# A change to a kernel

A Trainium2 kernel in raw Bass. Each change is traced through the code before it is run; then its result is given, and at the end why.

## The inputs

From the reference program:

~~~python
D_MODEL = 1024
BATCH = 1
SEQ = 256
DEPTH = 2
GRID_W = 64
D_GROUP = 256
N_GROUPS = 4
D_MIX = N_GROUPS * D_GROUP
HEAD_DIM = 64
CONV_A_WIDTH = 31
CONV_B_WIDTH = 3
SWA_Q_HEADS = D_GROUP // HEAD_DIM
SWA_KV_HEADS = 2
SWA_WINDOW = 128
SWA_BLOCK = 128
NA_HEADS = D_GROUP // HEAD_DIM
NA_KH_MAX = 8
NA_KW = 16
ROPE_THETA = 10000.0
EPS = 1e-6
NEG_INF = -1e30
SPLIT_SIZES = (
    D_GROUP, D_GROUP, D_GROUP,
    D_GROUP, D_GROUP, D_GROUP, D_GROUP,
    SWA_Q_HEADS * HEAD_DIM, SWA_KV_HEADS * HEAD_DIM,
    SWA_KV_HEADS * HEAD_DIM, D_GROUP,
    NA_HEADS * HEAD_DIM, NA_HEADS * HEAD_DIM,
    NA_HEADS * HEAD_DIM, D_GROUP,
)
D_IN = sum(SPLIT_SIZES)
D_MIX_2 = D_MODEL
FOX_WIDTH = D_MIX_2 // 4
DIL_WIDTH = D_MIX_2 // 4
HGRN_WIDTH = D_MIX_2 // 2
FOX_HEADS = FOX_WIDTH // HEAD_DIM
DIL_HEADS = DIL_WIDTH // HEAD_DIM
HGRN_EXPAND = 128
HGRN_HEADS = HGRN_WIDTH // HGRN_EXPAND
HGRN_VDIM = HGRN_WIDTH // HGRN_HEADS
HGRN_FDIM = HGRN_HEADS * HGRN_EXPAND
def setup_inputs(seed=0):
    out = dict(first_inputs(seed))
    for name, value in second_inputs(seed + 1).items():
        if name != "x":
            out[name + "_2"] = value
    return out
def setup_inputs(seed=0):
    import zlib
    import numpy as np
    out = dict(_drawn_inputs(seed))
    spreads = {}
    factors = {'conv_a_b': 4.641,
     'ln_a_g': 3.039,
     'ln_a_b': 8.0,
     'swa_sink': 8.0,
     'na_rpb': 5.955,
     'ffn1_norm_2': 4.644,
     'mix_norm_2': 4.104,
     'hgrn_lower_bounds_2': 31.968,
     'hgrn_out_norm_2': 22.678,
     'ffn2_norm_2': 5.581,
     'final_norm_2': 8.283}
    for name, (base, spread) in spreads.items():
        noise = np.random.default_rng([zlib.crc32(name.encode()), seed]).standard_normal(out[name].shape)
        drawn = base * np.exp(spread * noise) if base else spread * noise
        out[name] = jnp.asarray(drawn.astype(out[name].dtype))
    for name, factor in factors.items():
        out[name] = (out[name] * factor).astype(out[name].dtype)
    return out
~~~

## The kernel

This version passes the check below. Parts that the changes do not touch are left out, as marked.

~~~python
from contextlib import ExitStack
import numpy as np
import concourse.bass as bass
from concourse import mybir
F32 = mybir.dt.float32
F32R = mybir.dt.float32r
I32 = mybir.dt.int32
ACT = mybir.ActivationFunctionType
ALU = mybir.AluOpType
P = 128
TOKENS = 256
D = 1024
NCOL = 512
FF = 2816
NFF = FF // 256
NFT = FF // P
EPS = 1e-6
NEG = -1e30
TPU = 2
NR = 5
NS = 6
# ... lines 22 to 44 left out
def constants():
# ... lines 46 to 58 left out
    mult = ((d >= 0) & (d <= 128)).astype(np.int64) + ((d >= 0) & (d % 4 == 0)) + ((d >= 0) & (d % 16 == 0))
# ... lines 60 to 69 left out
    put("negh", np.full((P, 16), -0.5))
# ... lines 71 to 97 left out
UNIT = TPU * NCOL
START = tuple(sum(TILES[p] for p, _ in PHASES[:n]) for n in range(len(PHASES) + 1))
NTILES = START[-1]
NUNITS = NTILES // TPU
SPLIT_UNITS = 3
FUSED = PHASES.index(("f1", 0))
# ... lines 104 to 109 stand in the diff
MISC = {
    "b1": ("sum", "gate", "cq", "ck", "dq", "dk", "sC0a", "sC0b", "sD0a", "sD0b", "tC00", "tC01", "vC0", "sC1a", "sC1b",
           "tD00", "tD01", "vD0", "sD1a", "sD1b", "tC10", "tC11", "vC1", "tD10", "tD11", "vD1", "yC", "yD", "conv",
           "bx", "yA", "bz"),
    "f": ("sum", "rbc"),
    "mix": ("lb0", "lb1", "ff", "sum", "cum", "qk0", "qk1", "qk2", "qk3", "fq0", "fq1", "fk0", "fk1",
# ... lines 116 to 120 left out
def bank_plan():
    plan, count, pair, turn = {}, [0] * 8, 0, 0
    def use(n, name, bank):
        plan[n, name] = bank, count[bank]
        count[bank] += 1
    for n, (kind, _) in enumerate(PHASES):
        for c in range(7 if kind in ("b1", "mix") else NFF):
            for t in range(2):
                use(n, ("in", c, t), 2 * pair + t)
# ... lines 130 to 135 stand in the diff
        if n == FUSED:
            names = names + ("gfx",)
        for name in names:
            use(n, name, 4 + turn % 4)
            turn += 1
    for name in ("sum", "last"):
        use(END, name, 4 + turn % 4)
        turn += 1
    return plan
def pieces(u):
    return TPU * min(u, SPLIT_UNITS) + max(u - SPLIT_UNITS, 0)
def piece_of(tile):
    u, j = divmod(tile, TPU)
    return pieces(u) + (j if u < SPLIT_UNITS else 0) + 1
def level_view(ap, n):
    return ap.rearrange("p (b s i) -> p b s i", s=2, i=n)
APART = ((64, slice(0, 64)), (32, slice(0, 32)), (32, slice(64, 96)))
def apart_slot(n, keys):
    return slice(0, 64) if n == 64 else slice(64 + keys.start // 2, 96 + keys.start // 2)
def program(nc, x_in, w_in, par_in, cst_in, lev_in, msk_in, pos_in, rpb_in, lng_in, lnb_in, out):
    ctx = ExitStack()
    def sb(name, shape, dt=F32, where=None):
        return (where or ctx).enter_context(nc.sbuf_tensor("s_" + name, shape, dt))
# ... lines 159 to 171 stand in the diff
    msk = sb("msk", [P, 5, 64], I32)
    cosd = sb("cosd", [P, 2, 8])
    sind = sb("sind", [P, 2, 8])
    lbc = sb("lbc", [P, 2, 2, 4])
    ffw = sb("ffw", [P, 2 * 64 + 120], F32R)
# ... lines 177 to 185 left out
    pb = [ctx.enter_context(nc.psum_tensor(f"pb{b}", [P, NCOL], F32)) for b in range(8)]
    junk = sb("junk", [P, 2, P], mybir.dt.bfloat16)
    sq = sb("sq", [P, 2, NCOL])
    ssum = sb("ssum", [P, TOKENS])
    rbc = sb("rbc", [P, 2, TOKENS])
    arena = ExitStack()
    hh = sb("hh", [P, NFT, TOKENS], F32R, arena)
    hl = sb("hl", [P, NFT, TOKENS], F32R, arena)
# ... lines 194 to 266 left out
    sums_at = (ssum[:, :], rbc[:, 1, :])
# ... lines 268 to 278 left out
    ld_gain, ld_par, ld_cst, ld_first = sem("ld_gain"), sem("ld_par"), sem("ld_cst"), sem("ld_first")
    ld_x = [sem(f"ld_x{q}") for q in range(4)]
    ld_w = [sem(f"ld_w{i}") for i in range(NR)]
    ld_ln, ld_nab, ld_lev, ld_late, st_out = sem("ld_ln"), sem("ld_nab"), sem("ld_lev"), sem("ld_late"), sem("st_out")
    main_done = sem("main_done")
    filled = {b: sem(f"filled{b}") for b in range(4, 8)}
    emptied = [sem(f"emptied{b}") for b in range(8)]
# ... lines 286 to 291 stand in the diff
    pads_done, nab_done, sig_done, conv_done = sem("pads_done"), sem("nab_done"), sem("sig_done"), sem("conv_done")
    bn_done, lnr_done, affine_done, act_a_done = sem("bn_done"), sem("lnr_done"), sem("affine_done"), sem("act_a_done")
    ya_done, cv_done, dv_done, rope_done = sem("ya_done"), sem("cv_done"), sem("dv_done"), sem("rope_done")
    yh_done, gate_c_done, gate_d_done = sem("yh_done"), sem("gate_c_done"), sem("gate_d_done")
    bcx_done, bconv_done, bsilu_done, yb_done = sem("bcx_done"), sem("bconv_done"), sem("bsilu_done"), sem("yb_done")
    sink_done, den_done = sem("sink_done"), sem("den_done")
    low_s = {a: sem("low_s" + a) for a in "CDFL"}
    exp_s = {a: sem("exp_s" + a) for a in "CDFL"}
    rec_s = {a: sem("rec_s" + a) for a in "CDFL"}
    lb_step, lb_exp, lb_done = sem("lb_step"), sem("lb_exp"), sem("lb_done")
    ffw_high, ffw_done, turn_step, turn_sin = sem("ffw_high"), sem("ffw_done"), sem("turn_step"), sem("turn_sin")
    am_zero, ones_done = sem("am_zero"), sem("ones_done")
# ... lines 304 to 310 stand in the diff
        return 2 * tile + t + 1
    def projected(n, c, t):
        return half(START[n] + 8 * c + 7, t)
    def out_done(n, q):
        return half(START[n] + (88 + 11 * q + 10 if PHASES[n][0] in ("f1", "f2") else 56 + 8 + 2 * q + 1), 1)
    def bank(n, name):
        return plan[n, name][0]
    def psum(n, name):
        return pb[plan[n, name][0]]
    def full(n, name):
        b, before = plan[n, name]
        return filled[b], before + 1
    def fill(n, name):
        return filled[plan[n, name][0]], 1
    def gone(n, name):
        b, before = plan[n, name]
        return emptied[b], before + 1
# ... lines 328 to 335 left out
    def sum_count(n, kind):
        return sq_item(n, 2 if n == END else 3, kind) + 1
    def rms_count(n):
        return n + 1 + (6 if n >= FUSED else 0)
# ... lines 340 to 348 left out
    def flat(ap):
        return ap.rearrange("p a b -> p (a b)")
# ... lines 351 to 353 left out
        return TOKENS if a in "CD" else P * (t + 1)
# ... lines 355 to 361 left out
    def pe_program(pe):
        at = [0]
        def claim(n, name):
            b, before = plan[n, name]
            if before:
                pe.wait_ge(emptied[b], before)
            return pb[b]
        def project_tokens(n, tile, c, k):
            u, j = divmod(tile, TPU)
            s = u % NS
            hi, lo = (w[:, s, NCOL * j:NCOL * (j + 1)] for w in (wh, wl))
            if j == 0 or u < SPLIT_UNITS:
                pe.wait_ge(low_done, piece_of(tile))
            if c == 0:
                pe.wait_ge(xl_done, x_parts(n) + k + 1)
            for t in range(2):
                ts = slice(P * t, P * (t + 1))
                o = (claim(n, ("in", c, t)) if k == 0 else psum(n, ("in", c, t)))[:, :]
                pe.matmul(o, xh[:, k, ts], hi, start=k == 0, stop=False)
                pe.matmul(o, xh[:, k, ts], lo, start=False, stop=False)
                pe.matmul(o, xl[:, k, ts], hi, start=False, stop=k == 7).then_inc(main_done, 1)
        def project_features(n, tile, c, k):
            u, j = divmod(tile, TPU)
            s = u % NS
            if j == 0 or u < SPLIT_UNITS:
                pe.wait_ge(low_done, piece_of(tile))
            if c == 0:
                pe.wait_ge(xl_done, x_parts(n) + k + 1)
            for i in range(2):
                o2 = claim(n, ("in", c, i)) if k == 0 else psum(n, ("in", c, i))
                for v in range(2):
                    w = slice(NCOL * j + P * (2 * i + v), NCOL * j + P * (2 * i + v + 1))
                    o = o2[:, TOKENS * v:TOKENS * (v + 1)]
                    pe.matmul(o, wh[:, s, w], xh[:, k, :], start=k == v == 0, stop=False, skip_group_check=True)
                    pe.matmul(o, wh[:, s, w], xl[:, k, :], start=False, stop=False, skip_group_check=True)
                    r = pe.matmul(o, wl[:, s, w], xh[:, k, :], start=False, stop=k == 7, skip_group_check=True)
                r.then_inc(main_done, 1)
        def project_out(n, tile, q, pair, first, last):
            u, j = divmod(tile, TPU)
            s = u % NS
            if j == 0:
                pe.wait_ge(low_done, piece_of(tile))
            o2 = claim(n, ("out", q)) if first else psum(n, ("out", q))
            for m, (ah, al) in enumerate(pair):
                for v in range(2):
                    w = slice(NCOL * j + TOKENS * m + P * v, NCOL * j + TOKENS * m + P * (v + 1))
                    o = o2[:, TOKENS * v:TOKENS * (v + 1)]
                    pe.matmul(o, wh[:, s, w], ah, start=first and m == v == 0, stop=False, skip_group_check=True)
# ... lines 410 to 415 stand in the diff
            ks = Y_ORDER[kind][4 * g + 2 * m:4 * g + 2 * m + 2]
            if q == 0:
                if kind == "b1" and ks[0] == 2:
                    pe.wait_ge(yb_done, l + 1)
                elif kind == "b1":
                    pe.wait_ge(*gone(n, {0: "yA", 4: "yC", 6: "yD"}[ks[0]]))
                else:
                    pe.wait_ge(*gone(n, {0: "yF", 2: "yL", 4: "g0", 6: "g1"}[ks[0]]))
            parts = y1 if kind == "b1" else (y2r if ks[0] > 3 else y2)
            project_out(n, tile, q, [tuple(p[:, k % (8 if kind == "b1" else 4), :] for p in parts) for k in ks],
                        g == m == 0, g == m == 1)
        def out_of_feed(n, tile, i):
# ... lines 428 to 434 stand in the diff
                tile = at[0]
                i = tile - START[n]
                if kind in ("b1", "mix"):
                    if i < 56:
                        project_tokens(n, tile, i // 8, i % 8)
# ... lines 440 to 446 left out
        def turn(o, src, last):
            r = pe.transpose(o, src, ident)
            if last is not None:
                r.then_inc(*last)
        def norm_sums(n, kinds):
            ones = cview("ones", 2)
            pe.wait_ge(sum_done, sum_count(n, kinds - 1))
            o = claim(n, "sum")
            if n == 0:
                pe.wait_ge(ld_cst, 16)
            for kind in range(kinds):
                for t in range(2):
                    c = 4 * kind + 2 * t
                    r = pe.matmul(o[:, c:c + 2], sums_at[kind][:, P * t:P * (t + 1)], ones, start=c == 0, stop=n != END,
                                  skip_group_check=True)
            if n != END:
                r.then_inc(*fill(n, "sum"))
        def spread(n, name, row, ready):
            pe.wait_ge(rms_step, ready)
            o = claim(n, name)
            for t in range(2):
                turn(o[:, P * t:P * (t + 1)], rs[:, row, t:t + 1].to_broadcast([P, P]), fill(n, name) if t else None)
        def score(n, a, t, q_of, k_of):
            nk = keys_of(a, t)
            for h in range(4):
                if h < 2:
                    claim(n, f"s{a}{t}" + "ab"[h])
# ... lines 474 to 476 left out
        def turn_weights(n, a, t):
# ... lines 478 to 480 left out
            for kt in range(keys_of(a, t) // P):
                name = f"t{a}{t}{kt}"
                o = claim(n, name)
                for h in range(4):
                    turn(o[:, P * h:P * (h + 1)], s[:, h, P * kt:P * (kt + 1)], fill(n, name) if h == 3 else None)
        def weigh(n, a, t, value):
# ... lines 487 to 489 left out
            o = claim(n, f"v{a}{t}")
# ... lines 491 to 495 left out
        def turn_block(n, name, src, count=2):
            o = claim(n, name)
# ... lines 498 to 579 left out
        def mixers2(n):
# ... lines 581 to 594 left out
            def levels(h, t):
                ex = exs[h % 2][:, t, :, :]
                lev0 = 1 - t
                pe.wait_ge(exk_done, exk_count(l, h, t))
# ... lines 599 to 741 left out
            for t in range(2):
                o = claim(n, f"o{t}")
# ... lines 744 to 756 left out
        for n, (kind, _) in enumerate(PHASES):
            if kind == "b1":
                mixers1(n)
            elif kind == "mix":
                mixers2(n)
# ... lines 762 to 770 stand in the diff
        spread(END, "last", NORM[END], rms_count(END))
    def act_program(act):
        at = [0]
        def copy(o, src, scale=1.0):
            return act.activation(o, src, ACT.Copy, scale=scale)
        def split(n, upto):
            while at[0] < min(START[n] // TPU + upto, NUNITS):
                u = at[0]
                r, s, parts = u % NR, u % NS, TPU if u < SPLIT_UNITS else 1
                w = UNIT // parts
                if u >= NS:
                    act.wait_ge(main_done, 2 * TPU * (u - NS + 1))
                for c in range(parts):
# ... lines 784 to 787 left out
                    copy(wh[:, s, w * c:w * (c + 1)], wraw[:, r, w * c:w * (c + 1)]).then_inc(high_done, 1)
                at[0] += 1
        def input_high(n, q):
            if n == 0:
                act.wait_ge(ld_x[q], 16)
# ... lines 793 to 796 left out
                act.wait_ge(gfg_done, 1)
            for k in (2 * q, 2 * q + 1):
                copy(xh[:, k, :], x[:, k, :], gain_of(n, k)).then_inc(xh_done, 1)
        def squares(n, q):
            for kind in range(kinds_of(n)):
                item = sq_item(n, q, kind)
# ... lines 803 to 808 stand in the diff
        def next_input(n, at_units):
            for q in range(4):
                split(n, at_units[q])
                if n + 1 < END:
# ... lines 813 to 822 stand in the diff
            st = at_of(a).stat
            for h in range(4):
                if h < 2:
                    act.wait_ge(low_s[a], low_count(l, t, h))
                else:
                    act.wait_ge(*gone(n, f"s{a}{t}" + "ab"[h % 2]))
                s = at_of(a).s[:, slot, h, 0:nk]
                act.activation(s, s, ACT.Exp, bias=st[:, slot, 0, h:h + 1], scale=-1.0,
# ... lines 831 to 834 left out
        def turned_weights(n, a, t, kt, before):
            name = f"t{a}{t}{kt}"
            act.wait_ge(*full(n, name))
            if before:
                act.wait_ge(*full(n, before))
            copy(at_of(a).pt[:, kt, :, :].rearrange("p h q -> p (h q)"), psum(n, name)[:, :]).then_inc(*empty(n, name))
        def y_high(n, name, parts, k):
            act.wait_ge(*full(n, name))
            copy(flat(parts[0][:, k:k + 2, :]), psum(n, name)[:, :]).then_inc(yh_done, 1)
        def mixers1(n):
            l = PHASES[n][1]
            r = lambda t: rs[:, NORM[n], t:t + 1]
            split(n, 9 if l else 11)
            act.wait_ge(rs_done, n + 1)
            for t in range(2):
                act.wait_ge(main_done, projected(n, 0, t))
                act.activation(ha[:, t, :], psum(n, ("in", 0, t))[:, 256:512], ACT.Sigmoid, scale=r(t)).then_inc(sig_done, 1)
            def padded():
                act.wait_ge(*full(n, "gate"))
                copy(hp[:, :, 15:271], psum(n, "gate")[:, :].rearrange("p (c t) -> p c t", c=2)).then_inc(*empty(n, "gate"))
            def window_values():
                for t in range(2):
                    act.wait_ge(main_done, projected(n, 1, t))
                    copy(cv[:, t, :], psum(n, ("in", 1, t))[:, 384:512], r(t)).then_inc(cv_done, 1)
# ... lines 859 to 868 left out
            act.wait_ge(*full(n, "cq"))
            copy(flat(cqt[:, :, :]), psum(n, "cq")[:, :]).then_inc(*empty(n, "cq"))
            split(n, 17)
            for t in range(2):
                act.wait_ge(main_done, projected(n, 2, t))
                o = psum(n, ("in", 2, t))
                copy(dqk[:, t, 0:256], o[:, 0:256], rs8[:, NORM[n], t:t + 1])
                copy(dqk[:, t, 256:512], o[:, 256:512], r(t)).then_inc(*empty(n, ("in", 2, t)))
            split(n, 18)
            act.wait_ge(*full(n, "dq"))
            copy(flat(dqt[:, :, :]), psum(n, "dq")[:, :]).then_inc(*empty(n, "dq"))
            act.wait_ge(*full(n, "dk"))
            copy(flat(dkt[:, :, :]), psum(n, "dk")[:, :]).then_inc(*empty(n, "dk"))
# ... lines 882 to 888 left out
            for t in range(2):
                act.wait_ge(main_done, projected(n, 3, t))
                copy(dv[:, t, :], psum(n, ("in", 3, t))[:, 0:256], r(t)).then_inc(dv_done, 1)
            for t in range(2):
                act.activation(az[:, t, :], psum(n, ("in", 3, t))[:, 256:512], ACT.Silu, scale=r(t)).then_inc(
# ... lines 894 to 909 left out
            for t in range(2):
                act.wait_ge(main_done, projected(n, 4, t))
                act.activation(cdz[:, t, :], psum(n, ("in", 4, t))[:, :], ACT.Silu, scale=r(t)).then_inc(
# ... lines 913 to 923 left out
            for t in range(2):
                act.wait_ge(main_done, projected(n, 5, t))
                copy(bcx[:, t, :], psum(n, ("in", 5, t))[:, 0:256], r(t)).then_inc(bcx_done, 1)
# ... lines 927 to 929 left out
            act.wait_ge(*full(n, "bx"))
            copy(bp[:, :, 1:257], psum(n, "bx")[:, :].rearrange("p (c t) -> p c t", c=2)).then_inc(*empty(n, "bx"))
# ... lines 932 to 935 left out
            for t in range(2):
                act.wait_ge(main_done, projected(n, 6, t))
                act.activation(bz[:, t, :], psum(n, ("in", 6, t))[:, 256:512], ACT.Silu, scale=r(t)).then_inc(bsilu_done, 1)
# ... lines 939 to 942 left out
            copy(flat(y1[0][:, 2:4, :]), flat(bacc[:, :, :])).then_inc(yh_done, 1)
            next_input(n, (38, 39, 40, 41))
        def feed(n):
# ... lines 946 to 950 left out
            def hidden_high(c):
                for j in range(2):
                    act.wait_ge(hb_done, NFT * fi + 2 * c + j + 1)
                    copy(hh[:, 2 * c + j, :], hb[:, j, :]).then_inc(hh_done, 1)
            split(n, 10 if n == FUSED else 8)
            for name, slot in (("rbc", RBC_SLOT[n]),) + ((("gfx", 1),) if n == FUSED else ()):
                act.wait_ge(*full(n, name))
                copy(rbc[:, slot, :], psum(n, name)[:, 0:TOKENS]).then_inc(*empty(n, name))
# ... lines 959 to 970 left out
        def mixers2(n):
# ... lines 972 to 975 left out
            for j in range(2):
                act.wait_ge(*full(n, f"lb{j}"))
                copy(lbb[:, j, :], psum(n, f"lb{j}")[:, :]).then_inc(*empty(n, f"lb{j}"))
            split(n, 6)
            act.wait_ge(*full(n, "ff"))
            copy(fzt[0:8, :], psum(n, "ff")[0:8, 0:TOKENS]).then_inc(fzt_done, 1)
# ... lines 982 to 985 left out
            act.activation(fz[:, 1, :, :], fz[:, 1, :, :], ACT.Exp, scale=-1.0).then_inc(fz_act, 1)
# ... lines 987 to 990 left out
            for t in range(2):
                act.wait_ge(main_done, projected(n, 0, t))
                o = psum(n, ("in", 0, t))[:, :]
                act.activation(fg[:, t, :], o, ACT.Sigmoid, scale=r(t)).then_inc(fsig_done, 1)
                act.activation(kk[:, t, :], o, ACT.Sigmoid, scale=rsn[:, NORM[n], t:t + 1]).then_inc(*empty(n, ("in", 0, t)))
# ... lines 996 to 1000 left out
            for t in range(2):
                split(n, 10 + t)
                act.wait_ge(lf_sum, 2 * l + t + 1)
                copy(lfh[:, t, :], fg[:, t, :]).then_inc(lfh_done, 1)
            split(n, 13)
            for t in range(2):
                act.wait_ge(main_done, projected(n, 1, t))
                act.activation(qq[:, t, :], psum(n, ("in", 1, t))[:, :], ACT.Silu, scale=r(t)).then_inc(*empty(n, ("in", 1, t)))
            def keys_queries(h):
                act.wait_ge(*full(n, f"qk{h}"))
                act.wait_ge(fg_step, 8 * l + 8)
                copy(qkt[:, h, :, :].rearrange("p a b -> p (a b)"), psum(n, f"qk{h}")[:, :]).then_inc(*empty(n, f"qk{h}"))
            def decays(h, t):
                for j in range(2):
                    name = f"e{h}{t}" + "ab"[j]
                    act.wait_ge(*full(n, name))
                    if h > 1:
                        act.wait_ge(*full(n, f"x{h - 2}"))
                    act.activation(exs[h % 2][:, t, 4 * j:4 * j + 4, :].rearrange("p a b -> p (a b)"), psum(n, name)[:, :],
                                   ACT.Exp).then_inc(*empty(n, name))
            def crossed(h):
                act.wait_ge(*full(n, f"x{h}"))
                copy(ax[:, h, :], psum(n, f"x{h}")[:, 0:P]).then_inc(*empty(n, f"x{h}"))
# ... lines 1024 to 1028 left out
            for t in range(2):
                act.wait_ge(main_done, projected(n, 2, t))
                o = [psum(n, ("in", 2, t))[:, 256 * j:256 * (j + 1)].rearrange("p (h d) -> p h d", h=4) for j in range(2)]
                copy(fqk[:, t, 0, :, 0:64], o[0], rs8[:, NORM[n], t:t + 1])
                copy(fqk[:, t, 1, :, 0:64], o[1], r(t)).then_inc(*empty(n, ("in", 2, t)))
            keys_queries(3)
            split(n, 18)
            for p in range(2):
                act.wait_ge(*full(n, f"fq{p}"))
                copy(flat(fqt[0:66, 2 * p:2 * p + 2, :]), psum(n, f"fq{p}")[0:66, :]).then_inc(*empty(n, f"fq{p}"))
# ... lines 1039 to 1045 left out
            for t in range(2):
                act.wait_ge(main_done, projected(n, 3, t))
                copy(vv[:, t, :], psum(n, ("in", 3, t))[:, :], r(t)).then_inc(*empty(n, ("in", 3, t)))
# ... lines 1049 to 1061 left out
            act.wait_ge(*full(n, "fk1"))
            for t in range(2):
                act.wait_ge(main_done, projected(n, 4, t))
                o = psum(n, ("in", 4, t))
                copy(dlqk[:, t, 0:256], o[:, 0:256], rs8[:, NORM[n], t:t + 1])
                copy(dlqk[:, t, 256:512], o[:, 256:512], r(t)).then_inc(*empty(n, ("in", 4, t)))
            crossed(2)
            split(n, 27)
            act.wait_ge(*full(n, "lq"))
            copy(flat(fqt[:, 0:2, :]), psum(n, "lq")[:, :]).then_inc(*empty(n, "lq"))
# ... lines 1072 to 1075 left out
            for t in range(2):
                act.wait_ge(main_done, projected(n, 5, t))
                act.activation(fg[:, t, :], psum(n, ("in", 5, t))[:, :], ACT.Sigmoid, scale=r(t)).then_inc(*empty(n, ("in", 5, t)))
# ... lines 1079 to 1085 left out
            for t in range(2):
                act.wait_ge(main_done, projected(n, 6, t))
                copy(hv[:, t, :], psum(n, ("in", 6, t))[:, :], r(t)).then_inc(*empty(n, ("in", 6, t)))
            y_high(n, "yL", y2, 2)
            split(n, 34)
            for i in range(8):
                t, h = divmod(i, 4)
# ... lines 1093 to 1096 left out
                               accum_out=hs[:, t, h:h + 1]).then_inc(hsq_done, 1)
            split(n, 36)
            for k in range(4):
                act.wait_ge(*full(n, f"g{k // 2}"))
                copy(y2r[0][:, k, :], psum(n, f"g{k // 2}")[:, TOKENS * (k % 2):TOKENS * (k % 2 + 1)],
# ... lines 1102 to 1107 stand in the diff
        for q in range(4):
            input_high(0, q)
            split(0, q + 1)
        split(0, 5)
        for q in range(4):
            squares(0, q)
        for n, (kind, _) in enumerate(PHASES):
# ... lines 1115 to 1120 left out
    def dve_program(dve):
        at = [0]
        def split(n, upto):
            while at[0] < min(START[n] // TPU + upto, NUNITS):
                u = at[0]
                r, s, parts = u % NR, u % NS, TPU if u < SPLIT_UNITS else 1
                w = UNIT // parts
                for c in range(parts):
                    dve.wait_ge(high_done, pieces(u) + c + 1)
                    part = slice(w * c, w * (c + 1))
                    dve.tensor_tensor(wl[:, s, part], wraw[:, r, part], wh[:, s, part].bitcast(F32),
                                      ALU.subtract).then_inc(low_done, 1)
                at[0] += 1
        def input_low(n, q):
            for k in (2 * q, 2 * q + 1):
                dve.wait_ge(xh_done, x_parts(n) + k + 1)
                dve.scalar_tensor_tensor(xl[:, k, :], x[:, k, :], gain_of(n, k), xh[:, k, :].bitcast(F32), ALU.mult,
                                         ALU.subtract).then_inc(xl_done, 1)
# ... lines 1139 to 1147 stand in the diff
                if n + 1 < END:
                    input_low(n + 1, q)
        def mean_squares(n):
            i = NORM[n]
            sums = lambda kind: psum(n, "sum")[:, 4 * kind:4 * kind + 4].rearrange("p (t s) -> p t s", s=2)[:, :, 0]
            dve.wait_ge(*full(n, "sum"))
            if n == FUSED:
                dve.tensor_scalar(ms[:, i, :], sums(0), 1.0 / D, EPS, ALU.mult, ALU.add)
                dve.tensor_scalar(ms[:, 10, :], sums(1), 1.0 / D, None, ALU.mult).then_inc(*empty(n, "sum"))
            else:
                dve.tensor_scalar(ms[:, i, :], sums(0), 1.0 / D, EPS, ALU.mult, ALU.add).then_inc(*empty(n, "sum"))
        def scores_low(n, a, t, mask, scale, before, sink=None):
            l = PHASES[n][1]
            nk, slot, st = keys_of(a, t), SLOT[a, t], at_of(a).stat
            if before:
                dve.wait_ge(*full(n, before))
            for h in range(4):
                name = f"s{a}{t}" + "ab"[h % 2]
                if h < 2:
                    dve.wait_ge(*full(n, name))
                dve.tensor_tensor_reduce(
                    at_of(a).s[:, slot, h, 0:nk], score_place(n, a, t, h), mask(h), -scale,
                    3.0e38 if sink is None else sink[:, h:h + 1], ALU.add, ALU.min, st[:, slot, 0, h:h + 1]).then_inc(
# ... lines 1171 to 1176 left out
        def reciprocals(n, a, t):
# ... lines 1178 to 1180 left out
            if a == "C":
                dve.tensor_tensor(st[:, slot, 1, :], st[:, slot, 1, :], st[:, slot, 2, :], ALU.add).then_inc(den_done, 1)
                dve.wait_ge(den_done, 2 * l + t + 1)
            dve.reciprocal(st[:, slot, 3, :], st[:, slot, 1, :]).then_inc(rec_s[a], 1)
        def weighed(n, a, t, o):
            l = PHASES[n][1]
            dve.wait_ge(*full(n, f"v{a}{t}"))
            dve.wait_ge(rec_s[a], 2 * l + t + 1)
            dve.tensor_tensor(
                o[:, t, :].rearrange("p (h d) -> p h d", h=4),
                psum(n, f"v{a}{t}")[:, 0:256].rearrange("p (h d) -> p h d", h=4),
                at_of(a).stat[:, SLOT[a, t], 3, :].unsqueeze(2).to_broadcast([P, 4, 64]), ALU.mult).then_inc(
                    *empty(n, f"v{a}{t}"))
        def y_low(n, name, parts, k):
            dve.wait_ge(yh_done, yh_count(n, name))
            dve.tensor_tensor(flat(parts[1][:, k:k + 2, :]), psum(n, name)[:, :], flat(parts[0][:, k:k + 2, :]).bitcast(F32),
                              ALU.subtract).then_inc(*empty(n, name))
        def lower_bounds_start():
# ... lines 1199 to 1206 left out
            dve.tensor_tensor(s, e0, e1, ALU.add).then_inc(lb_step, 1)
            dve.wait_ge(lb_step, 4)
            dve.reciprocal(s, s).then_inc(lb_step, 1)
        def lower_bounds_end():
# ... lines 1211 to 1217 left out
            dve.tensor_tensor(c[1], e0, e1, ALU.add).then_inc(lb_step, 1)
# ... lines 1219 to 1221 left out
            for j in range(2):
# ... lines 1223 to 1225 left out
                dve.tensor_scalar(lbc[:, j, 0, :], c[j], -1.0, 1.0, ALU.mult, ALU.add).then_inc(lb_done, 1)
# ... lines 1227 to 1233 left out
        def mixers1(n):
# ... lines 1235 to 1237 left out
            def conv(upto):
                while taps[0] < upto:
                    j = taps[0]
                    for ct in range(2):
                        w = pcol("aw", 62 * l + 31 * ct + j)
                        if j == 0:
# ... lines 1244 to 1247 left out
                            dve.tensor_scalar(acc[:, ct, :], hp[:, ct, 0:256], w, pcol("ab", 2 * l + ct), ALU.mult,
                                              ALU.add).then_inc(conv_done, 1)
                        else:
                            dve.wait_ge(conv_done, 62 * l + 2 * (j - 1) + ct + 1)
                            dve.scalar_tensor_tensor(acc[:, ct, :], hp[:, ct, j:j + 256], w, acc[:, ct, :], ALU.mult,
                                                     ALU.add).then_inc(conv_done, 1)
                    taps[0] += 1
            def rotate(t):
# ... lines 1256 to 1270 left out
                dve.tensor_tensor(cr1[:, t, :], cr1[:, t, :], cr2[:, t, :], ALU.add).then_inc(rope_done, 1)
# ... lines 1272 to 1289 left out
            def short_conv(first, last):
                for j in range(first, last):
                    for ct in range(2):
# ... lines 1293 to 1296 left out
                        else:
                            dve.wait_ge(bconv_done, 6 * l + 2 * (j - 1) + ct + 1)
                            dve.scalar_tensor_tensor(bacc[:, ct, :], bp[:, ct, j:j + 256], w, bacc[:, ct, :], ALU.mult,
                                                     ALU.add).then_inc(bconv_done, 1)
            def layer_norm():
                o = psum(n, "conv")
                dve.wait_ge(*full(n, "conv"))
# ... lines 1304 to 1342 left out
            dve.wait_ge(*full(n, "ck"))
# ... lines 1344 to 1437 left out
        def feed(n):
# ... lines 1439 to 1447 left out
            def hidden(c):
                for j in range(2):
                    dve.wait_ge(sg_done, NFT * fi + 2 * c + j + 1)
                    dve.tensor_tensor(hb[:, j, :], sg[:, j, :], gu[:, j, 1, :], ALU.mult).then_inc(hb_done, 1)
            def hidden_low(c):
                for j in range(2):
                    dve.wait_ge(hh_done, NFT * fi + 2 * c + j + 1)
# ... lines 1455 to 1481 left out
        def mixers2(n):
# ... lines 1483 to 1490 left out
            for t in range(2):
                dve.scalar_tensor_tensor(fz[:, 0, t, :], o[:, 8 * t:8 * t + 4], r(t), pcols("foxb", 4 * l, 4), ALU.mult,
                                         ALU.add).then_inc(fz_step, 1)
                dve.wait_ge(fz_step, 5 * l + 2 * t + 1)
                dve.scalar_tensor_tensor(fz[:, 0, t, :], o[:, 8 * t + 4:8 * t + 8], r(t), fz[:, 0, t, :], ALU.mult,
                                         ALU.add).then_inc(*(empty(n, "ff") if t else (fz_step, 1)))
# ... lines 1497 to 1502 left out
            def forget_gate(t):
# ... lines 1504 to 1510 left out
                dve.tensor_tensor(f, f, lbb[:, 1, :], ALU.add).then_inc(fg_step, 1)
# ... lines 1512 to 1519 left out
            dve.wait_ge(*full(n, "cum"))
# ... lines 1521 to 1524 left out
            for t in range(2):
                dve.wait_ge(lfln_done, 4 * l + 3 + t)
                dve.tensor_tensor(fg[:, t, :], fg[:, t, :], ho[:, t, :], ALU.add).then_inc(lf_sum, 1)
# ... lines 1528 to 1539 left out
            for p in range(2):
                dve.wait_ge(*full(n, f"fk{p}"))
                dve.tensor_copy(flat(fkt[0:66, 2 * p:2 * p + 2, :]), psum(n, f"fk{p}")[0:66, :]).then_inc(*empty(n, f"fk{p}"))
            def weights_head(h, t):
# ... lines 1544 to 1546 left out
                if t == 0:
                    dve.tensor_tensor(ex[:, 0, :], ex[:, 0, :], qkt[:, h, 0, 0:P], ALU.mult).then_inc(exk_done, 1)
            def weights(h, t, first, last):
                ex = exs[h % 2][:, t, :, :]
                lev0 = 1 - t
                for v in range(first, last):
# ... lines 1553 to 1558 left out
                    dve.tensor_tensor(eb, eb, qk, ALU.mult).then_inc(exk_done, 1)
            def weights_tail(h):
                ex = exs[h % 2][:, 1, :, :]
                dve.tensor_tensor(ex[:, 7, :], ex[:, 7, :], qkt[:, h, 1, P:TOKENS], ALU.mult).then_inc(exk_done, 1)
# ... lines 1563 to 1571 left out
            def blocks(h, t):
                name, step = f"l{h}{t}", 7 * (8 * l + 2 * h + t)
                o = psum(n, name)
                dve.wait_ge(*full(n, name))
# ... lines 1576 to 1578 left out
                for m, keys in APART:
                    dve.tensor_copy(am[keys, h, t, keys.start + m:keys.stop + m], o[keys, apart_slot(m, keys)]).then_inc(am_done, 1)
                for v in range(2, 7):
                    m = 64 >> v
                    b = lambda ap: ap.rearrange("p (b i) -> p b i", i=m)
                    dve.wait_ge(am_done, step + v + 1)
                    dve.copy_predicated(level_view(am[:, h, t, :], m)[:, :, 1, :], b(msk[:, v - 2, :]),
                                        b(o[:, 64 * v:64 * (v + 1)])).then_inc(*((am_done, 1) if v < 6 else empty(n, name)))
            def turned_weights(a, t, before):
                name = f"t{a}{t}0"
                dve.wait_ge(*full(n, name))
                if before:
                    dve.wait_ge(*full(n, before))
# ... lines 1592 to 1596 left out
            def turn_dilated(t):
# ... lines 1598 to 1609 left out
                dve.tensor_tensor(x2, tmp[2], tmp[3], ALU.add).then_inc(turned_done, 1)
            def head_values(t):
                dve.wait_ge(*full(n, f"o{t}"))
# ... lines 1613 to 1656 left out
            dve.wait_ge(*full(n, "lk"))
            dve.tensor_copy(flat(fkt[:, 0:2, :]), psum(n, "lk")[:, :]).then_inc(*empty(n, "lk"))
# ... lines 1659 to 1664 left out
            dve.wait_ge(*full(n, "yF"))
# ... lines 1666 to 1696 left out
        for n, (kind, _) in enumerate(PHASES):
            if kind == "b1":
                mixers1(n)
            elif kind == "mix":
                mixers2(n)
            else:
# ... lines 1703 to 1713 stand in the diff
                for kind in range(kinds_of(n)):
                    item = sq_item(n, q, kind)
                    first, second = (sq[:, item % 2, TOKENS * v:TOKENS * (v + 1)] for v in range(2))
                    pool.wait_ge(sq_done, 2 * item + 2)
                    if q == 0:
                        if n:
                            pool.wait_ge(*full(n - 1, "sum"))
                        pool.tensor_tensor(sums_at[kind], first, second, ALU.add).then_inc(sum_done, 1)
                    else:
                        pool.tensor_tensor(first, first, second, ALU.add).then_inc(pair_done, 1)
                        pool.wait_ge(pair_done, item - sq_item(n, 0, kinds_of(n) - 1) + pairs_before(n))
                        pool.wait_ge(sum_done, item + 1 - kinds_of(n))
                        pool.tensor_tensor(sums_at[kind], sums_at[kind], first, ALU.add).then_inc(sum_done, 1)
        def pairs_before(n):
            return 3 * n + (3 if n > FUSED else 0)
        def root(n):
            i = NORM[n]
            half_power = cview("negh", 2)
            pool.wait_ge(*gone(n, "sum"))
# ... lines 1733 to 1736 left out
            if n == FUSED:
# ... lines 1738 to 1744 left out
                pool.tensor_scalar(m2, m2, EPS, None, ALU.add).then_inc(rms_step, 1)
# ... lines 1746 to 1750 left out
            if n != END:
                pool.tensor_scalar(rs8[:, i, :], rs[:, i, :], 0.125, None, ALU.mult)
                pool.tensor_scalar(rsn[:, i, :], rs[:, i, :], -1.0, None, ALU.mult).then_inc(rs_done, 1)
        def mixers1(n):
# ... lines 1755 to 1764 left out
            for j, src in enumerate((lng_in, lnb_in)):
                pool.dma_start(ln[:, j, :], bcast(src, 256, 256 * l)).then_inc(ld_ln, 16)
            pool.wait_ge(ld_nab, 16 * (l + 1))
            for t in range(2):
                pool.tensor_tensor(nab[:, t, :, :], nab[:, t, :, :], cview("nat", 64).unsqueeze(1).to_broadcast([P, 16, 64]),
                                   ALU.add).then_inc(nab_done, 1)
# ... lines 1771 to 1773 left out
            pool.tensor_scalar(lnr[:, :], bmv[:, :, 1], EPS, None, ALU.add).then_inc(lnr_done, 1)
# ... lines 1775 to 1778 left out
            pool.tensor_tensor(an[:, :, :], an[:, :, :], ln[:, 0:1, :].to_broadcast([P, 2, 256]), ALU.mult).then_inc(affine_done, 1)
            pool.wait_ge(affine_done, 2 * l + 1)
            pool.tensor_tensor(an[:, :, :], an[:, :, :], ln[:, 1:2, :].to_broadcast([P, 2, 256]), ALU.add).then_inc(affine_done, 1)
        def rotation():
# ... lines 1783 to 1792 left out
            pool.tensor_tensor(a, cview("freq", 8).unsqueeze(1).to_broadcast([P, 2, 8]),
                               posf[:, :].unsqueeze(2).to_broadcast([P, 2, 8]), ALU.mult).then_inc(turn_step, 1)
            for d, (magic, hi, lo) in enumerate(digits):
                after()
                pool.tensor_scalar(h, a, magic, magic, ALU.add, ALU.subtract).then_inc(turn_step, 1)
# ... lines 1798 to 1802 left out
                pool.tensor_scalar(m, f, whole, whole, ALU.add, ALU.subtract).then_inc(turn_step, 1)
# ... lines 1804 to 1808 left out
                pool.tensor_tensor(f, f, t1, ALU.add).then_inc(turn_step, 1)
# ... lines 1810 to 1812 left out
                else:
                    pool.tensor_tensor(total, total, f, ALU.add).then_inc(turn_step, 1)
# ... lines 1815 to 1817 left out
            pool.tensor_tensor(total, total, t1, ALU.add).then_inc(turn_step, 1)
            for dst, quarter in ((sind, 0.0), (cosd, 0.25)):
                after()
                pool.tensor_scalar(t1, total, quarter, None, ALU.add).then_inc(turn_step, 1)
                after()
                pool.tensor_scalar(m, t1, whole, whole, ALU.add, ALU.subtract).then_inc(turn_step, 1)
# ... lines 1824 to 1829 left out
        def mixers2(n):
# ... lines 1831 to 1840 left out
            hs8 = flat(hs[:, :, :])
            pool.wait_ge(hsq_done, 8 * (l + 1))
            pool.tensor_scalar(hs8, hs8, 1.0 / P, EPS, ALU.mult, ALU.add).then_inc(hrms_step, 1)
# ... lines 1844 to 1848 left out
        for n, (kind, _) in enumerate(PHASES):
            if kind == "b1":
                mixers1(n)
            elif kind == "mix":
                mixers2(n)
            else:
                root(n)
                if n == FUSED:
# ... lines 1857 to 1862 stand in the diff
        def load_unit(u):
            if u >= NR:
                sp.wait_ge(low_done, pieces(u - NR + 1))
            sp.dma_start(wraw[:, u % NR, :], w_in[u]).then_inc(ld_w[u % NR], 16)
        def load_bias(n):
# ... lines 1868 to 1874 stand in the diff
        load_x(1)
        for u in range(1, NR):
            load_unit(u)
            if u < 3:
                load_x(u + 1)
        sp.dma_start(cst[:, :], cst_in[:, :]).then_inc(ld_cst, 16)
        for u in range(NR, NUNITS):
            load_unit(u)
            if u == 14:
                load_bias(0)
            elif u == 28:
                sp.dma_start(flat(msk[:, :, :]), msk_in[:, :]).then_inc(ld_late, 16)
# ... lines 1887 to 1894 stand in the diff
    with nc.Block() as block:
        @block.sync
        def _(e):
            sp_program(e)
        @block.scalar
# ... lines 1900 to 1912 left out
def block1_columns():
    at = {g: 256 * i for i, g in enumerate(B1_GROUPS)}
# ... lines 1915 to 1925 left out
def pack_weights(a, phases):
    out = np.empty((sum(TILES[p] for p, _ in phases), P, NCOL), np.float32)
    n = 0
    def chunks(w):
# ... lines 1930 to 1932 left out
        m //= NCOL
        out[n:n + k * m].reshape(m, k, P, NCOL)[...] = w.reshape(k, P, m, NCOL).transpose(2, 0, 1, 3)
# ... lines 1935 to 1945 left out
    for p, l in phases:
# ... lines 1947 to 1952 left out
        else:
            name = "ffn1" if p == "f1" else "ffn2"
            g, u = a[name + "_w_gate_2"][l], a[name + "_w_up_2"][l]
            chunks(np.stack([g.reshape(D, NFT, P), u.reshape(D, NFT, P)], 2).reshape(D, 2 * FF))
# ... lines 1957 to 2012 left out
~~~

## The check

Each version is built for the chip and then run in the instruction-level simulator with its race detector on. The run must end, and the outputs must be finite and agree with the reference within bounds. A version can fail by a data race, a semaphore race, a deadlock, NaN or inf, wrong values, a read of memory that it has not written, or a refusal by the build. The simulator fills memory that was never written with NaN and refuses most reads of bytes that still belong to an earlier tile. The race detector takes semaphore waits and drains, with what follows from them, as order. Queue order serves between TensorE's matmuls and transposes, except in the row-tile case below; on another engine it does not order a compute instruction's write after an earlier compute instruction's read, whatever the distance. It also counts as data races, when nothing orders them, two engines on one PSUM bank and 32-partition quadrant, reads included; two matmuls from different row tiles of one tiling mode into one bank and quadrant; and two Pool instructions in which different Q7 cores both read or both write the same 16 partitions, the cores being counted from each operand's start partition. A wait on an engine's compute instruction covers its earlier compute instructions. Most reads of SBUF or PSUM bytes last written under another tensor's name are refused, padding included.

## Change 1, to the kernel above

~~~diff
--- before.py
+++ after.py
@@ -104,6 +104,7 @@
 END = len(PHASES)
 RBC_SLOT = {2: 0, 4: 1, 5: 0, 7: 1}
 TURN_STEPS = 62
+LAST_OUT = (("out", 3), ("out", "3b"))
 FEEDS = [n for n, (kind, _) in enumerate(PHASES) if kind in ("f1", "f2")]
 NORM = {n: n for n in range(END)}
 NORM[END] = 11
@@ -130,6 +131,8 @@
             pair = 1 - pair
         for q in range(4):
             use(n, ("out", q), 2 * pair + q % 2)
+            if n == END - 1 and q == 3:
+                use(n, LAST_OUT[1], 2 * (1 - pair))
             if q % 2:
                 pair = 1 - pair
         names = MISC[kind if kind in MISC else "f"]
@@ -159,13 +162,13 @@
     def sem(name):
         return ctx.enter_context(nc.semaphore(name))
     wraw = sb("wraw", [P, NR, UNIT])
-    sb("gap0", [P, 16])
     wh = sb("wh", [P, NS, UNIT], F32R)
     wl = sb("wl", [P, NS, UNIT], F32R)
-    sb("gap1", [P, 16])
     x = sb("x", [P, 8, TOKENS])
+    sb("gap0", [P, 16])
     xh = sb("xh", [P, 8, TOKENS], F32R)
     xl = sb("xl", [P, 8, TOKENS], F32R)
+    sb("gap1", [P, 16])
     cst = sb("cst", [P, NCST])
     par = sb("par", [P, NPAR])
     mlev = sb("mlev", [P, NLEV], F32R)
@@ -286,6 +289,7 @@
     high_done, low_done = sem("high_done"), sem("low_done")
     xh_done, xl_done, xs_done = sem("xh_done"), sem("xl_done"), sem("xs_done")
     sq_done, pair_done, sum_done, last_sq = sem("sq_done"), sem("pair_done"), sem("sum_done"), sem("last_sq")
+    last_x, last_kept = sem("last_x"), sem("last_kept")
     ms_done, rms_step, rs_done, gfg_done = sem("ms_done"), sem("rms_step"), sem("rs_done"), sem("gfg_done")
     junk_done, gained = sem("junk_done"), sem("gained")
     sg_done, hb_done, hh_done, hl_done = sem("sg_done"), sem("hb_done"), sem("hh_done"), sem("hl_done")
@@ -304,7 +308,8 @@
     fzt_done, fz_step, fz_act, cum_done = sem("fzt_done"), sem("fz_step"), sem("fz_act"), sem("cum_done")
     fsig_done, kk_done, fg_step, lfln_done = sem("fsig_done"), sem("kk_done"), sem("fg_step"), sem("lfln_done")
     lf_sum, lfh_done, lf_done, dia_done = sem("lf_sum"), sem("lfh_done"), sem("lf_done"), sem("dia_done")
-    exk_done, am_done, last_done = sem("exk_done"), sem("am_done"), sem("last_done")
+    exk_done, am_done = sem("exk_done"), sem("am_done")
+    last_done = [sem(f"last_done{q}") for q in range(4)]
     rot_done, turned_done = sem("rot_done"), sem("turned_done")
     hsq_done, hrms_step, hgate_done, y2h_done = sem("hsq_done"), sem("hrms_step"), sem("hgate_done"), sem("y2h_done")
     def half(tile, t):
@@ -410,6 +415,19 @@
                     pe.matmul(o, wh[:, s, w], al, start=False, stop=False, skip_group_check=True)
                     r = pe.matmul(o, wl[:, s, w], ah, start=False, stop=last and m == 1, skip_group_check=True)
             r.then_inc(main_done, 2)
+        def project_last(n, tile, pair, first, last):
+            u, j = divmod(tile, TPU)
+            s = u % NS
+            if j == 0:
+                pe.wait_ge(low_done, piece_of(tile))
+            for v, name in enumerate(LAST_OUT):
+                o = (claim(n, name) if first else psum(n, name))[:, 0:TOKENS]
+                for m, (ah, al) in enumerate(pair):
+                    w = slice(NCOL * j + TOKENS * m + P * v, NCOL * j + TOKENS * m + P * (v + 1))
+                    pe.matmul(o, wh[:, s, w], ah, start=first and m == 0, stop=False, skip_group_check=True)
+                    pe.matmul(o, wh[:, s, w], al, start=False, stop=False, skip_group_check=True)
+                    r = pe.matmul(o, wl[:, s, w], ah, start=False, stop=last and m == 1, skip_group_check=True)
+                r.then_inc(main_done, 1)
         def out_of_mixers(n, tile, i):
             g, q, m = i // 8, i % 8 // 2, i % 2
             kind, l = PHASES[n]
@@ -428,7 +446,8 @@
             q, f = i // 11, 2 * (i % 11)
             if q == 0:
                 pe.wait_ge(hl_done, NFT * FEEDS.index(n) + f + 2)
-            project_out(n, tile, q, [(hh[:, j, :], hl[:, j, :]) for j in (f, f + 1)], f == 0, f == NFT - 2)
+            project = project_last if n == END - 1 and q == 3 else lambda n, tile, *a: project_out(n, tile, q, *a)
+            project(n, tile, [(hh[:, j, :], hl[:, j, :]) for j in (f, f + 1)], f == 0, f == NFT - 2)
         def tiles(n, upto):
             kind = PHASES[n][0]
             while at[0] < START[n] + upto:
@@ -762,9 +781,10 @@
             else:
                 feed(n)
         ones = cview("ones", 2)
-        pe.wait_ge(last_sq, 2)
         o = psum(END, "sum")
         for c in range(2 * TOKENS // P):
+            if c % 2 == 0:
+                pe.wait_ge(last_sq, c // 2 + 1)
             r = pe.matmul(o[:, 2 * (c % 2):2 * (c % 2) + 2], sq[:, 1, P * c:P * (c + 1)], ones, start=False, stop=c > 1,
                           skip_group_check=True)
         r.then_inc(*fill(END, "sum"))
@@ -803,6 +823,8 @@
                 if item > 1:
                     act.wait_ge(sum_done, item - 1)
                 for v in range(2):
+                    if n == END and q == 3:
+                        act.wait_ge(last_x, v + 1)
                     act.activation(sq[:, item % 2, TOKENS * v:TOKENS * (v + 1)], x[:, 2 * q + v, :], ACT.Square,
                                    scale=pcol("gf", 2 * q + v) if kind else 1.0).then_inc(
                                        last_sq if n == END and q == 3 else sq_done, 1)
@@ -813,10 +835,14 @@
                     input_high(n + 1, q)
                     squares(n + 1, q)
                 else:
-                    act.wait_ge(*gone(n, ("out", q)))
+                    if q < 3:
+                        act.wait_ge(*gone(n, ("out", q)))
                     squares(END, q)
                     copy(y[:, 2 * q, :], x[:, 2 * q, :], pcol("gl", 2 * q))
                     copy(y[:, 2 * q + 1, :], x[:, 2 * q + 1, :], pcol("gl", 2 * q + 1)).then_inc(gained, 1)
+            if n + 1 == END:
+                act.wait_ge(*full(END, "last"))
+                copy(ssum[:, :], psum(END, "last")[:, 0:TOKENS]).then_inc(last_kept, 1)
         def exponential(n, a, t):
             l = PHASES[n][1]
             nk, slot = keys_of(a, t), SLOT[a, t]
@@ -1102,6 +1128,7 @@
                      pcol("hn", 4 * l + k)).then_inc(y2h_done, 1)
             next_input(n, (38, 39, 40, 41))
         act.dma_start(par[:, 0:NGAIN], par_in[:, 0:NGAIN]).then_inc(ld_gain, 16)
+        act.dma_start(flat(x[:, 0:2, :]), x_in[:, 0:NCOL]).then_inc(ld_x[0], 16)
         act.dma_start(par[:, NGAIN:], par_in[:, NGAIN:]).then_inc(ld_par, 16)
         act.wait_ge(junk_done, 1)
         copy(junk[:, 0, 0:1], junk[:, 0, 0:1])
@@ -1139,9 +1166,16 @@
         def next_input(n, scale, at_units):
             for q in range(4):
                 split(n, at_units[q])
-                dve.wait_ge(main_done, out_done(n, q))
+                if n + 1 < END or q < 3:
+                    dve.wait_ge(main_done, out_done(n, q))
                 if n == FUSED and q == 0:
                     dve.wait_ge(xs_done, 8)
+                if n + 1 == END and q == 3:
+                    for v, name in enumerate(LAST_OUT):
+                        dve.wait_ge(main_done, out_done(n, q) - 1 + v)
+                        xs = x[:, 6 + v, :]
+                        dve.scalar_tensor_tensor(xs, psum(n, name)[:, 0:TOKENS], scale, xs, ALU.mult, ALU.add).then_inc(last_x, 1)
+                    return
                 xs = flat(x[:, 2 * q:2 * q + 2, :])
                 dve.scalar_tensor_tensor(xs, psum(n, ("out", q))[:, :], scale, xs, ALU.mult, ALU.add).then_inc(
                     *empty(n, ("out", q)))
@@ -1703,11 +1737,11 @@
                 feed(n)
         mean_squares(END)
         dve.wait_ge(*full(END, "last"))
-        for q in range(4):
+        for q in (0, 2, 3):
             yq = y[:, 2 * q:2 * q + 2, :]
             dve.wait_ge(gained, q + 1)
             dve.tensor_tensor(yq, yq, psum(END, "last")[:, 0:TOKENS].unsqueeze(1).to_broadcast([P, 2, TOKENS]),
-                              ALU.mult).then_inc(last_done, 1)
+                              ALU.mult).then_inc(last_done[q], 1)
     def pool_program(pool):
         def add_squares(n):
             for q in range(3 if n == END else 4):
@@ -1857,6 +1891,10 @@
                     rotation()
             add_squares(n + 1)
         root(END)
+        yq = y[:, 2:4, :]
+        pool.wait_ge(gained, 2)
+        pool.wait_ge(last_kept, 1)
+        pool.tensor_tensor(yq, yq, ssum[:, :].unsqueeze(1).to_broadcast([P, 2, TOKENS]), ALU.mult).then_inc(last_done[1], 1)
     def sp_program(sp):
         def load_x(q):
             sp.dma_start(flat(x[:, 2 * q:2 * q + 2, :]), x_in[:, NCOL * q:NCOL * (q + 1)]).then_inc(ld_x[q], 16)
@@ -1868,7 +1906,6 @@
             if n:
                 sp.wait_ge(*gone(n - 1, ("out", 3)))
             sp.dma_start(nab[:, :, :, :].rearrange("p a b c -> p (a b c)"), rpb_in[PHASES[n][1]]).then_inc(ld_nab, 16)
-        load_x(0)
         for j, landed in enumerate((ld_w[0], ld_first)):
             c = slice(NCOL * j, NCOL * (j + 1))
             sp.dma_start(wraw[:, 0, c], w_in[0, :, c]).then_inc(landed, 16)
@@ -1887,8 +1924,8 @@
                 sp.dma_start(posi[:, :], pos_in[:, :]).then_inc(ld_late, 16)
             elif u == 49:
                 load_bias(1)
-        for q in range(4):
-            sp.wait_ge(last_done, q + 1)
+        for q in (0, 2, 1, 3):
+            sp.wait_ge(last_done[q], 1)
             sp.dma_start(out[:, NCOL * q:NCOL * (q + 1)], flat(y[:, 2 * q:2 * q + 2, :])).then_inc(st_out, 16)
         sp.wait_ge(st_out, 64)
         sp.wait_ge(ld_par, 16)
~~~

### Trace

1. The hunks, in order.
- `LAST_OUT` names `("out", 3)` and `("out", "3b")`.
- `bank_plan`: one more use, `"3b"`, in bank `2 * (1 - pair)` in the last phase.
- `gap0` and `gap1` move; the total size is the same.
- New semaphores `last_x`, `last_kept`; `last_done` becomes four.
- PE `project_last`: the last quarter goes to two banks, `main_done` +1 per half.
- `out_of_feed` selects it for `n == END - 1`, `q == 3`.
- PE tail: `last_sq` is awaited at 1, then 2.
- ACT `squares` waits on `last_x`.
- ACT `next_input`: the `gone` wait is dropped for q = 3; a new copy of PSUM `"last"` into `ssum`, incrementing `last_kept`.
- The load of `x[:, 0:2, :]` moves to the ACT queue.
- DVE `next_input`: quarter 3 is added in two halves, incrementing `last_x`.
- DVE tail scales q = 0, 2, 3 from PSUM `"last"`.
- Pool scales `y[:, 2:4, :]` from `ssum`.
- SP drops `load_x(0)` and stores in order 0, 2, 1, 3.

2. Banks of the last phase. Let p be `pair` on entering the out loop. out0 is bank 2p, out1 is 2p+1, then `pair` flips. out2 is 2(1-p), out3 is 2(1-p)+1. The new line runs before the second flip, with `pair` = 1-p, so `"3b"` is 2p, the bank of out0, one use later. The `claim` waits `emptied[2p] >= before`, which DVE's `empty(n, ("out", 0))` supplies at q = 0. That step needs only `out_done(n, 0)`, so there is no cycle. Banks 0 to 3 have no later use: the END names take `4 + turn % 4`. The missing `empty` for out3 and `"3b"` matters only to `gone(n, ("out", 3))`, now skipped in ACT. `load_bias` uses `gone(n - 1, ...)` for an early phase.

3. `main_done` counts. Each tile still adds 2. For the last tile T = START+88+33+10 = START+131, `out_done` = 2T+2. The v = 0 half brings 2T+1, the v = 1 half 2T+2. DVE waits `out_done - 1 + v`: 2T+1, then 2T+2. At 2T+1 DVE reads bank out3 while PE writes bank 2p: different banks. PE never writes out3 after that. Increments come from matmuls, and the Trainium skill (PSUM — Partial Sum Buffer) states that matmuls complete in program order, so each count has one meaning.

4. Accumulation in `project_last`. Each bank gets `start=True` once, at `first and m == 0`, on its own bank, and holds one group over columns 0:256. The slice `w` equals that of `project_out`, so v = 0 is feature chunk 6 and v = 1 chunk 7, matching `x[:, 6 + v, :]`. The early `return` in DVE skips only `input_low(n + 1, q)`, which is guarded by `n + 1 < END`.

5. `last_x` and `last_sq`. ACT squares `x[:, 6 + v, :]` after `last_x >= v + 1`, both increments from DVE. The later copies `y <- x[:, 6]`, `x[:, 7]` stand behind the wait for 2. PE chunks c = 0, 1 read `sq[:, 1, 0:256]` after `last_sq >= 1`; c = 2, 3 read 256:512 after 2. These are the halves v = 0 and v = 1 that ACT writes. Each read follows its writer.

6. The moved load of `x[:, 0:2, :]`. It is a plain fp32 copy from the ACT queue with its own semaphore `ld_x[0]`, incremented by 16. `input_high(0, 0)` waits `ld_x[0] >= 16`; DVE's `input_low` follows through `xh_done`. The wait names the DMA's completion, so the issuing queue is immaterial.

7. Writing `ssum` in ACT. Is the copy ordered after the earlier readers? PE reads `ssum` in `norm_sums`, a Pool add wrote it last, covered by `sum_done`. ACT waits `full(END, "last")`, incremented by the second transpose of `spread`, later on PE than those matmuls. A wait on an engine's compute instruction covers its earlier compute instructions, so the write is safe. Pool reads `ssum` after `last_kept >= 1`, under the same name, all 256 columns written.

8. Pool's product. Operands `y[:, 2:4, :]` and `ssum` are SBUF and start at partition 0. `gained >= 2` covers ACT's copies into `y[:, 2]` and `y[:, 3]`. DVE touches only `y` quarters 0, 2, 3. Earlier Pool accesses to `ssum` precede it through `sum_done`, PE, ACT and `last_kept`. SP waits `last_done[1] >= 1` before storing. Each `last_done[q]` has a single increment, which leaves no ambiguity.

9. Deadlock at the tail? ACT: four quarters, then the wait on `"last"`. `spread` needs `rms_step` from Pool `root(END)`, which needs `gone(END, "sum")` from DVE `mean_squares(END)`, which needs PE's fill, which needs `last_sq`, given by ACT before its new wait. Pool's new waits come after `root(END)`. The chain runs forward.

10. Readers of PSUM `"last"`. PE fills it in `spread(END, "last", ...)` and increments `filled[b]`. ACT:
`act.wait_ge(*full(END, "last"))`, then `copy(ssum[:, :], psum(END, "last")[:, 0:TOKENS])`.
DVE:
`dve.wait_ge(*full(END, "last"))`, then for q = 0, 2, 3 `dve.wait_ge(gained, q + 1)` and a `tensor_tensor` reading `psum(END, "last")[:, 0:TOKENS]`.
Both read the same bank on partitions 0 to 127. Is one ordered after the other?

11. DVE after ACT's copy? DVE waits `gained` at 1, 3, 4. All four increments lie inside ACT's `for q` loop, and the copy stands after the loop. `gained >= 4` covers ACT's earlier instructions, not the later copy. `last_kept` is awaited only in `pool_program`. The DVE tail is printed whole from `mean_squares(END)` onward, and its other waits, `full(END, "sum")` and `full(END, "last")`, are on PE's fills.

12. ACT's copy after DVE's reads? ACT's only wait before the copy is `full(END, "last")`. DVE's reads increment `last_done[q]`, awaited only by SP. So no order exists either way. By the time PE fills the bank, `gained >= 1` has long been met, and the same increment of `filled[b]` releases both engines together. The Trainium skill (PSUM — Partial Sum Buffer) states that ScalarE and VectorE on one bank and quadrant collide even when both only read, and the check counts this as a data race.

13. Remaining places. The gap moves leave the SBUF total unchanged, and 16 fp32 elements keep element alignment. Five semaphores are added net; the full count cannot be formed, since lines 194 to 278 are partly left out. `full(END, "last")` uses `filled[b]` for a bank from 4 to 7, which exists.

14. Weighing. Banks, counts, `ssum` and the tail chain close on printed lines. One fault remains: ACT's copy of PSUM `"last"` and DVE's three reads of that bank are unordered on every schedule, since no semaphore links them. The build should accept the kernel and the run should reach the tail, where the race detector is expected to report a PSUM bank conflict between ScalarE and VectorE.

Verdict before the run: it fails with a data race (chance of passing: 4 in 100).

### Result

The version failed with a data race.

~~~text
PsumBankConflict: PSUM bank conflict (core 0): DVE READ(pb4) and the earlier Activation READ(pb4) both use PSUM bank 4, partitions 0-31, and nothing orders them: the earlier instruction is Activation instruction #1044 and engine DVE is only synchronized with Activation instructions through #1041.
Prior Instruction I-3347 : ACT Activation wait:S[filled4]>=53 out=[dt.float32@s_ssum_set:[[256, 128], [1, 256]]] in=[dt.float32@pb4_set:[[512, 128], [1, 256]], 0, 1, 0] func=ActivationFunctionType.Copy  update:S[last_kept]++1
Current Instruction I-6244 : DVE TensorTensor wait:S[gained]>=1 out=[dt.float32@s_at2_s_set:[[2048, 128], [1, 512]]] in=[dt.float32@s_at2_s_set:[[2048, 128], [1, 512]], dt.float32@pb4_set:[[512, 128], [0, 2], [1, 256]]] op=AluOpType.mult  update:S[last_done0]++1
~~~

## Trying a fix

Steps 10 to 12 found this fault: Activation #1044 is the copy that increments `last_kept`, and the DVE read of `pb4` waits only `gained` >= 1, with Activation known through #1041. The repair has DVE await `last_kept` before its three products.

~~~diff
--- before.py
+++ after.py
@@ -1738,4 +1738,5 @@
         mean_squares(END)
         dve.wait_ge(*full(END, "last"))
+        dve.wait_ge(last_kept, 1)
         for q in (0, 2, 3):
             yq = y[:, 2 * q:2 * q + 2, :]
~~~

The copy now completes before any of DVE's three reads of bank 4, so the pair is ordered. ACT's copy waits only for the second transpose into `"last"`, which needs nothing from DVE after `mean_squares(END)`, so no cycle arises. `last_kept` has one increment and may have two waiters. The remaining risk is a second fault in the tail, in Pool's product or the stores, but steps 8 and 9 find those ordered. Chance of passing: 93 in 100.

The patched version passed the check.

The run confirms that the added wait orders the two readers; the patched version was not run on a chip. The patch cures the fault. "waits only `gained` >= 1" is false: `dve.wait_ge(*full(END, "last"))` also stands before that read. Given up is any overlap of DVE's q = 0 and q = 2 products with ACT's final `y` copies. ACT awaiting `last_done[3]` before its copy would also order the pair, but would put Pool's product behind all three of DVE's.

## Why change 1 failed

The rule is in the check's description and in the Trainium skill (PSUM — Partial Sum Buffer): two engines on one bank and 32-partition quadrant collide, reads included. Before the change DVE was the only printed reader of PSUM `"last"`.

On a chip. A run would go wrong whenever the two reads overlap in time: the page reports `PSUM_COLLISION` (status 1004) and mostly wrong data for overlapping ScalarE and VectorE reads.

The trace in hindsight. Steps 10 to 12 decided it, and they hold. Step 2 is wrong that DVE's add at q = 0 needs only `out_done(n, 0)`: it also stands behind `split(n, at_units[q])`, whose loop waits on `high_done`. No cycle arose, since the failing run reached the tail and the patched version passed. Step 2 assumed that left-out lines hold no other `gone(n, ("out", 3))` for the last phase; its remark on `load_bias` rests on the printed calls `load_bias(0)` and `load_bias(1)`. Step 4 is wrong that the early `return` skips only `input_low(n + 1, q)`: it also skips the full-width add of quarter 3 and its `empty(n, ("out", q))`. The two half adds replace that add, and step 2 treats the missing `empty`. Step 6 read the count from the printed `act.wait_ge(ld_x[q], 16)`; four other lines of `input_high` are left out. Step 9 rested on left-out lines of `root`. The open semaphore count of step 13 is settled: the build accepted the kernel. The trace named no second fault, and the patched version's run showed none.

To carry over. When a change adds a ScalarE or VectorE access to a PSUM bank that the other engine also reads or writes, check that semaphore waits order the two accesses, directly or through other engines, or that they use different banks or different 32-partition quadrants. A shared wait on TensorE's fill orders both readers after the writer, not against each other.
